# A change to a kernel

A Trainium2 kernel in raw Bass. Each change is traced through the code before it is run; then its result is given, and at the end why.

## The inputs

From the reference program:

~~~python
D_MODEL = 1024
BATCH = 1
SEQ = 1024
DEPTH = 1
CTX_LEN = 256
GRID_W = 64
D_F = D_MODEL // 2
N_FG = 4
FG = D_F // N_FG
D_M = D_MODEL // 2
N_H = 4
DH = D_M // N_H
CHUNK = 64
CONV_K = 3
N_GATE_KINDS = 4
FORGET_BIAS_LO = 3.0
FORGET_BIAS_HI = 6.0
N_BRANCH = 2
N_EXPERTS = 16
CAP_FACTOR = 2
D_FF_E = D_MODEL
EPS = 1e-6
OFF_F = 0
OFF_QK = OFF_F + D_F
OFF_V = OFF_QK + 2 * D_M
OFF_O = OFF_V + D_M
OFF_G = OFF_O + D_M
OFF_BR = OFF_G + N_GATE_KINDS * N_H
IN_COLS = OFF_BR + N_BRANCH * D_MODEL
D_G = D_MODEL // 4
N_GROUPS = 5
D_MIX = N_GROUPS * D_G
N_SUB = 4
HEAD_DIM = D_G // N_SUB
CONV_A = 3
CONV_D = 31
CHUNK_2 = 128
POOL_WINDOWS = (2, 4, 8, 16)
MEM_LEN = 256
LN_EPS = 1e-5
DEEPNORM_ALPHA = (2.0 * DEPTH) ** 0.25
DEEPNORM_BETA = (8.0 * DEPTH) ** -0.25
SPLIT_SIZES = (D_G, D_G, D_G, D_G, D_G, D_G, D_G, D_G, D_G, D_MIX)
D_IN = sum(SPLIT_SIZES)
SPLIT_OFFSETS = tuple(int(o) for o in np.cumsum(SPLIT_SIZES)[:-1])
_drawn_inputs = setup_inputs
def setup_inputs(seed=0):
    out = dict(first_inputs(seed))
    for name, value in second_inputs(seed + 1).items():
        if name != "x":
            out[name + "_2"] = value
    return out
def setup_inputs(seed=0):
    import zlib
    import numpy as np
    out = dict(_drawn_inputs(seed))
    spreads = {}
    factors = {'ctx': 7.316,
     'c_ctx': 6.714,
     'b_ada': 3.637,
     'g_norm1': 8.0,
     'g_norm2': 8.0,
     'g_final': 2.789,
     'mem_2': 4.315,
     'sg_ln_g_2': 29.144,
     'sg_ln_b_2': 29.714,
     'sg_b_2': 19.687,
     'pool_scale_2': 15.641,
     'cc_dw_b_2': 28.062,
     'cc_ln_g_2': 54.871,
     'cc_ln_b_2': 51.183,
     'w_kv_2': 3.981}
    for name, (base, spread) in spreads.items():
        noise = np.random.default_rng([zlib.crc32(name.encode()), seed]).standard_normal(out[name].shape)
        drawn = base * np.exp(spread * noise) if base else spread * noise
        out[name] = __import__('jax').numpy.asarray(drawn.astype(out[name].dtype))
    for name, factor in factors.items():
        out[name] = (out[name] * factor).astype(out[name].dtype)
    return out
~~~

## The kernel

This version passes the check below. Parts that the changes do not touch are left out, as marked.

~~~python
import math
import numpy as np
import concourse.bass as bass
from concourse import mybir
F32 = mybir.dt.float32
F32R = mybir.dt.float32r
U32 = mybir.dt.uint32
ALU = mybir.AluOpType
ACT = mybir.ActivationFunctionType
X = mybir.AxisListType.X
P = 128
D = 1024
KD = D // P
T = 1024
TT = T // P
# ... lines 16 to 30 left out
NE = 16
# ... lines 32 to 41 left out
QT_ = T // 4 + 1
# ... lines 43 to 51 left out
KINDS = {
# ... lines 53 to 59 left out
KIND_OF = {f"{what}_{kind}": kind for kind, names in KINDS.items() for what in names.split()}
KIND_OF |= {name: "evacuated" for name in "xm_ac xm_ctx gate_parts gate_rows v_rows xt_ac ot u aa_ac a5 pos qos memt k2 v2 lt vg yd yc apT xn_evac dg xa ba u2 xc q2".split()}
KIND_OF |= {name: "squares" for name in "squares squares2 squares3 csquares".split()}
KIND_OF |= {name: "scan_ac" for name in "dec e end".split()}
KIND_OF |= {name: "attention_ac" for name in "aexp csilu gsilu gh".split()}
KIND_OF |= {name: "step" for name in "ada_sum conv_sum cell_zero den norm1_rs norm2_rs norm3_rs af_max af_sum af_rs top_step g_stats g_aggr g_rs conv_a amax_raw arecip pool_step crs ln_step t2 mixb at x2t xr_ve".split()}
# ... lines 66 to 72 stand in the diff
class Signals:
    def __init__(self, nc):
# ... lines 75 to 83 left out
    def up(self, name, *event, by=1):
        kind = KIND_OF.get(name, name)
        value = self.now[kind] = self.now.get(kind, 0) + by
        if self.counting:
            self.values[(name, *event)] = self.values[name] = value
        return self.sem(name), by
    def landed(self, name, *event):
        return self.up(name, *event, by=16)
    def at(self, name, *event):
        if self.counting:
            return self.sem(name), 1
        return self.sem(name), self.values[(name, *event) if event else name]
class Banks:
    def __init__(self, at):
        self.at, self.of = at, {}
# ... lines 99 to 101 left out
    def take(self, fill, until, bank=None):
        if bank is None:
            bank = self.k % 8
            self.k += 1
        free, self.until[bank], self.of[fill] = self.until[bank], until, bank
        return bank, self.at(*free)
class Tensors:
    pass
def place(nc):
    t = Tensors()
    made = {}
    def sb(name, shape, dt=F32, at=None):
        nonlocal free
        size = 4 * math.prod(shape[1:])
        if at is None:
            at = free
        free = (at + size + 31) // 32 * 32
        made[name] = at
        return nc.alloc_sbuf_tensor_at(name, shape, dt, offset=at)
    free = (nc.sbuf_base + 31) // 32 * 32
    t.ident = sb("ident", [P, P])
    t.ones = sb("ones", [P, P])
# ... lines 124 to 133 left out
    t.ga1b = sb("ga1b", [P, D])
    t.ga2b = sb("ga2b", [P, D])
    t.mod1 = sb("mod1", [P, 4, KD])
    t.mod2 = sb("mod2", [P, 2, KD])
    t.small = sb("small", [P, 64])
    t.group_sum = sb("group_sum", [P, NE])
# ... lines 140 to 143 left out
    t.wslot = [sb(f"wslot{s}", [P, KD * 512]) for s in range(3)]
    slots = made["wslot0"]
    t.half = [t.wslot[n // 2][:, (n % 2) * 2048:(n % 2) * 2048 + 2048] for n in range(6)]
# ... lines 147 to 161 left out
    t.silu_pad = sb("silu_padded", [P, KD, 32])
# ... lines 163 to 169 stand in the diff
    t.cacc2 = sb("conv_acc_ctx", [P, NCTX])
# ... lines 171 to 178 left out
    t.dec_end = [sb(f"dec_end{d}", [P, NH, 1]) for d in range(2)]
# ... lines 180 to 185 stand in the diff
    xh = made["XT_hi"]
# ... lines 187 to 191 left out
    t.FTH = sb("FT_hi", [P, NH, T], F32R, at=slots + 2 * 16384)
# ... lines 193 to 199 stand in the diff
    behind_mg = free
    t.s1 = [sb(f"gate_f{n}", [P, 512]) for n in range(2)]
    t.tmp = [sb(f"attn_tmp{n}", [P, 512], at=None if n else behind_mg) for n in range(2)]
    t.wr = sb("w_router", [P, KD, 32])
# ... lines 204 to 207 left out
    t.af = sb("affinity", [P, 4, 64], at=made["params1"])
# ... lines 209 to 211 left out
    t.MH = sb("merged_hi", [P, KD, T], F32R, at=xh)
    t.ML = [sb(f"merged_lo{n}", [P, 4, T], F32R, at=a) for n, a in enumerate((mix, mg_b))]
    t.WH = [sb(f"w_out_hi{n}", [P, KD, 512], F32R, at=a) for n, a in enumerate((slots + 2 * 16384, mix + 16384))]
    t.WL = [sb(f"w_out_lo{n}", [P, KD, 512], F32R, at=slots + 16384 * n) for n in range(2)]
# ... lines 216 to 219 left out
    t.xm = sb("expert_x_mod", [P, KD, P])
    t.xh = sb("expert_xT_hi", [P, KD, P], F32R)
    t.xlo = sb("expert_xT_lo", [P, KD, P], F32R)
# ... lines 223 to 254 left out
    t.ln_mv = sb("ln_mv", [P, TT, 2])
    t.ln_sd = sb("ln_sd", [P, TT, 1])
    t.W1R = sb("w_out2_raw", [P, NMIX, 512], F32, at=w1)
    return t
def build(nc, A, C, out, scratch):
    t = place(nc)
    signals = Signals(nc)
    up, landed, at = signals.up, signals.landed, signals.at
    psum = [nc.alloc_psum_tensor(f"bank{b}", [P, BANK], F32) for b in range(8)]
    banks = Banks(at)
    take, bank_of = banks.take, banks.of
    rows_of = lambda ap: ap.rearrange("a (r p) -> (a r) p", p=P)
    row_of = lambda ap: ap.partition_broadcast(P).rearrange("p a n -> p (a n)")
    by_k = lambda ap: ap.rearrange("o (k p) n -> p (o k) n", p=P)
    w_ada, w_in, w_out, w_in2, w_out2 = (by_k(A[n]) for n in ("w_ada", "w_in", "w_out", "w_in_2", "w_out_2"))
    x_rows, ctx_rows = A["x"][0], A["ctx"][0]
    tile_of = lambda v, j: v[j * P:(j + 1) * P, :]
    xn_rows, x2_rows, xf_rows, ld_rows = (scratch[n] for n in ("xn", "x2", "xf", "ld"))
    out_rows = out.rearrange("b t n -> (b t) n")
    expert_w = A["experts"]
    as_cols = lambda s: s[:, :].rearrange("p (k n) -> p k n", k=KD)
    as_rows4 = lambda s: s.rearrange("p (k n) -> p k n", k=4)
    cols256 = lambda s: s.rearrange("p (k n) -> p k n", k=KD)
    halves = lambda n: slice(n * 512, (n + 1) * 512)
    blocks = lambda j: slice(j * P, (j + 1) * P)
# ... lines 280 to 299 left out
    MG = lambda k, cols: (MG_a if k < 4 else t.MG_b)[:, k % 4, cols]
    ML = lambda k, cols: t.ML[k // 4][:, k % 4, cols]
# ... lines 302 to 309 left out
    xn, junk2 = [t.FT[:, n, :] for n in range(3)], t.FT[:, 3, :]
# ... lines 311 to 315 left out
    af = t.af[:, :, :].rearrange("p j (h e) -> p j h e", h=2)[:, :, :, 0:NE]
    by_half = lambda v: v.rearrange("p (j h) a -> p j h a", h=2)
    LT = t.memory[:, :, :, :].rearrange("p a b n -> p (a b n)")
# ... lines 319 to 324 stand in the diff
    b2_raw = [t.half[0], t.half[1], t.half[4][:, 0:1024]]
    b2_at = lambda n: 2 if n == N_COLS + 2 else n % 2
    def b2_source(n):
        if n < N_COLS:
            return w_in2[:, :, 256 * B2_COLS[n]:256 * B2_COLS[n] + 256]
        k0, k1 = B2_ROWS[n - N_COLS]
# ... lines 331 to 351 left out
    XR = [t.XR_[:, j, :] for j in range(TT - 1)] + [t.memory[:, :, :, :].rearrange("p a b n -> p (a b n)")]
    lnr = [t.ga1b, t.ga2b]
# ... lines 354 to 363 left out
    def sync_program(sp):
# ... lines 365 to 386 left out
        for n, c in enumerate((OFF_QK, OFF_QK + 512, OFF_V)):
            sp.wait_ge(*at("ada_filled", n))
            sp.dma_start(as_cols(t.wslot[n]), w_in[:, :, c:c + 512]).then_inc(*landed(f"wslot{n}", "qk" if n < 2 else "v"))
        sp.wait_ge(*at("rows_turned", 2, KD - 1))
        sp.dma_start(RS, C["reset"]).then_inc(*landed("reset"))
        sp.dma_start(t.ga1b[:, :], row_of(A["b_ada"][:, 2 * D:3 * D])).then_inc(*landed("b_ada_rows", 0))
        sp.dma_start(t.ga2b[:, :], row_of(A["b_ada"][:, 5 * D:6 * D])).then_inc(*landed("b_ada_rows", 1))
# ... lines 394 to 407 left out
        for n in range(4):
            if n > 1:
                sp.wait_ge(*at("ada_half", n - 2))
            part, k0 = n // 2, 4 * (n % 2)
            sp.dma_start(ada_in_h[n % 2], w_ada[:, k0:k0 + 4, halves(4 + part)]).then_inc(*landed(f"ada_ring{n % 2}", n))
        sp.wait_ge(*at("ld_stored"))
        for d in range(2):
            sp.wait_ge(*at("qk_filled", 4 * d + 3, 768))
# ... lines 416 to 422 stand in the diff
        sp.wait_ge(*at("v_filled", NC - 1))
        sp.dma_start(as_cols(t.wslot[2]), w_in[:, :, OFF_O:OFF_O + 512]).then_inc(*landed("wslot2", "o"))
# ... lines 425 to 430 left out
        sp.dma_start(t.alt[:, :], C["alternating"]).then_inc(*landed("dft", 1))
        for n in range(12):
            if n > 1:
                sp.wait_ge(*at("ada_part", n - 2))
            sp.dma_start(ada_ring[n % 2], w_ada[:, :, 3 * D + 256 * n:3 * D + 256 * n + 256]).then_inc(*landed(f"ada_ring{n % 2}", 4 + n))
# ... lines 436 to 439 left out
        def branch_weights(name, tile):
            sp.dma_start(br_raw[name], A[f"branch_{name}"][tile, :, :].rearrange("p (k n) -> p k n", k=KD)).then_inc(*landed(f"half{BR[name]}", name, tile))
# ... lines 442 to 445 left out
        for tile in range(7):
            for m, name in enumerate("fm"):
                sp.wait_ge(*at("bg_filled", 2 * tile + 1, m))
# ... lines 449 to 457 stand in the diff
        for j in range(TT):
            sp.wait_ge(*at("x2", 1, j))
            sp.dma_start(tile_of(x2_rows, j), X2[:, j, :]).then_inc(*landed("x2_stored", j))
            if j > 0:
                sp.wait_ge(*at("xn", j - 1))
                sp.dma_start(tile_of(xn_rows, j - 1), xn[(j - 1) % 3]).then_inc(*landed(f"xn_stored{(j - 1) % 3}", j - 1))
        sp.wait_ge(*at("xn", TT - 1))
        sp.dma_start(tile_of(xn_rows, TT - 1), xn[(TT - 1) % 3]).then_inc(*landed(f"xn_stored{(TT - 1) % 3}", TT - 1))
        sp.wait_ge(*at("out_filled", 1, TT - 1))
        for n in range(N_UNITS):
            if n >= SLOTS:
                sp.wait_ge(*at("e_lo", n - SLOTS))
            sp.dma_start(t.half[n % SLOTS], expert_w[n // UNITS, n % UNITS, :, :]).then_inc(*landed(f"raw{n % SLOTS}", n))
# ... lines 471 to 473 left out
        sp.wait_ge(*at("scattered", NE - 1))
        for j in range(TT):
            sp.dma_start(XF[:, j, :], tile_of(x2_rows, j)).then_inc(*landed(f"rows{j}", "final"))
        for j in range(TT):
            sp.wait_ge(*at("xf", j))
            sp.dma_start(tile_of(xf_rows, j), XF[:, j, :]).then_inc(*landed("xf_stored", j))
        for n in range(2, N_COLS + 2):
            sp.wait_ge(*at("b2_filled", n - 2, 1, 1))
            sp.dma_start(b2_view(b2_raw, n), b2_source(n)).then_inc(*landed(f"b2_raw{n % 2}", n))
# ... lines 483 to 491 stand in the diff
            src, n = ((t.silu_rows, 16), (t.params1, 64), (t.params2, 72), (t.params3, 76))[i]
# ... lines 493 to 596 left out
                mm = pe.matmul(o, kw[d][:, h, :], t.V[:, c, h, :], start=True, stop=True)
            mm.then_inc(*up("added", s, d))
# ... lines 599 to 611 stand in the diff
        for bank in (0, 1, 4, 5):
            pe.wait_ge(*at(*banks.until[bank]))
# ... lines 614 to 661 left out
        for gi in range(NH):
# ... lines 663 to 666 left out
            for half in range(2):
                b, free = take(("u", gi, half), ("u", gi, half))
                pe.wait_ge(*free)
# ... lines 670 to 675 stand in the diff
        for j in range(16):
            mm = pe.matmul(psum[b][:, j:j + 1], ada_acc(j // 2)[:, blocks(j % 2)], t.ones[:, 0:1], start=True, stop=True)
# ... lines 678 to 696 left out
        b, free = take(("a5",), ("a5",))
# ... lines 698 to 718 left out
        for n in range(16):
            tile, half = n // 2, n % 2
            for m, name in enumerate("fm"):
# ... lines 722 to 725 left out
                product3(psum[b][:, :], br_hi[name], br_lo[name], 0, halves(half)).then_inc(*up("bg_filled", n, m))
            if half == 0:
                pe.wait_ge(*at("w_lo", "y", tile))
            for m, parts in enumerate((ft_parts, ot_parts)):
                b, free = take(("by", n, m), ("t1", n) if m == 0 else ("t2", n))
                pe.wait_ge(*free)
                for k in range(4):
# ... lines 733 to 735 left out
                    xh, xl = parts(k, halves(half))
                    pe.matmul(psum[b][:, :], wh, xh, start=k == 0, stop=False)
                    pe.matmul(psum[b][:, :], wh, xl, start=False, stop=False)
                    mm = pe.matmul(psum[b][:, :], wl, xh, start=False, stop=k == 3)
                mm.then_inc(*up("by_filled", n, m))
# ... lines 741 to 747 stand in the diff
                mm.then_inc(*up("xn_turned", j, half))
        def logits_part(half):
# ... lines 750 to 757 stand in the diff
                    k = 2 * g + n
                    mm = pe.matmul(psum[b][32 * g:32 * g + 32, :], t.wr[:, k, :], MG(k, halves(half)), start=n == 0, stop=n == 1, tile_position=(0, 32 * g))
            mm.then_inc(*up("lt_filled", half))
        for half in range(2):
            group = 1 if half else 4
            for j0 in range(0, TT, group):
# ... lines 764 to 768 left out
                for k in range(KD):
                    if j0 == 0:
                        pe.wait_ge(*at("wo_lo", half, k))
                        if half == 0:
                            pe.wait_ge(*at("ml", k))
                    for jj, bank in enumerate(taken):
                        js = blocks(j0 + jj)
                        pe.matmul(bank[:, :], t.MH[:, k, js], t.WH[half][:, k, :], start=k == 0, stop=False)
                        pe.matmul(bank[:, :], t.MH[:, k, js], t.WL[half][:, k, :], start=False, stop=False)
                        mm = pe.matmul(bank[:, :], ML(k, js), t.WH[half][:, k, :], start=False, stop=k == KD - 1)
# ... lines 779 to 781 left out
                    turn_rows(j0 - 2)
# ... lines 783 to 793 stand in the diff
        b, free = take(("at",), ("at",))
        pe.wait_ge(*free)
        for j in range(4):
            mm = pe.transpose(psum[b][0:64, blocks(j)], t.af[:, j, :], t.ident[:, :])
# ... lines 798 to 814 left out
        b, free = take(("top",), ("top",))
        pe.wait_ge(*free)
        pe.wait_ge(*at("top_list"))
# ... lines 818 to 826 left out
        for event in banks.until:
            pe.wait_ge(*at(*event))
# ... lines 829 to 835 stand in the diff
        def turn_hidden(e, half):
# ... lines 837 to 842 left out
        def expert_product(n, bank, x_hi, x_lo):
# ... lines 844 to 846 left out
            for k in range(4):
                kk = 4 * part + k
                pe.matmul(bank[:, :], x_hi[:, kk, :], t.e_hi[r][:, k, :], start=kk == 0, stop=False)
                pe.matmul(bank[:, :], x_hi[:, kk, :], t.e_lo[r][:, k, :], start=False, stop=False)
                mm = pe.matmul(bank[:, :], x_lo[:, kk, :], t.e_hi[r][:, k, :], start=False, stop=kk == KD - 1)
# ... lines 852 to 860 stand in the diff
                    expert_product(n, psum[u // 2], t.xh, t.xlo)
                    if u == 5:
                        turn_hidden(e, 0)
                    if u == 7 and e + 1 < NE:
# ... lines 865 to 933 left out
        b, free = take(("sgw",), ("wt",))
# ... lines 935 to 1042 left out
    def scalar_program(ac):
        filled = lambda *fill: psum[bank_of[fill]]
# ... lines 1045 to 1096 left out
        for c, n in SPANS:
            ac.wait_ge(*at("gates_filled", c))
            ac.activation(G[:, c:c + n], filled("gates", c)[0:16, 0:n], ACT.Identity, bias=t.bgates[:, 0:1]).then_inc(*up("gate_rows", c))
        ac.wait_ge(*at("gates_ve", "abs"))
        ac.activation(WA, WA, ACT.Exp, scale=-1.0).then_inc(*up("gates_ac", "exp"))
        ac.wait_ge(*at("gates_ac", "exp"))
        ac.activation(WA, WA, ACT.Ln, bias=1.0).then_inc(*up("gates_ac", "ln"))
# ... lines 1104 to 1106 left out
        ac.activation(M, M, ACT.Exp, scale=-1.0, bias=t.lnscale[:, 0:1]).then_inc(*up("gates_ac", "m"))
# ... lines 1108 to 1121 left out
        def value_rows(j):
            ac.wait_ge(*at("v_filled", j))
            ac.copy(t.V[:, j, :, 0:DH], filled("v", j)[:, :].rearrange("p (h n) -> p h n", h=NH)).then_inc(*up("v_rows", j))
        for j in range(NC - 4):
            value_rows(j)
        ac.wait_ge(*at("qk_silu", 7))
# ... lines 1128 to 1134 stand in the diff
                ac.wait_ge(*at("ld_x"))
            if s == 1:
# ... lines 1137 to 1160 left out
        def split_pair(hi, raw, name, event):
            ac.wait_ge(*at(f"half{raw}", name, event) if name in "fm" else at(f"half{raw}", name))
            ac.copy(cols256(t.half_r[hi]), cols256(t.half[raw])).then_inc(*up("w_hi", name, event))
# ... lines 1164 to 1187 left out
        for i in range(0, 8, 2):
            pair, nt = i // 4, i % 4
            ac.wait_ge(*at("aa_filled", i))
            ac.copy(AA[:, nt, 2 * pair:2 * pair + 2, :], filled("aa", i)[:, :].rearrange("p (g n) -> p g n", g=2)).then_inc(*up("aa_ac", i))
        ac.wait_ge(*at("a5_filled"))
        ac.copy(t.A5[:, :], filled("a5")[0:1, :]).then_inc(*up("a5"))
        ac.wait_ge(*at("folded", 3))
        for gi in range(NH):
# ... lines 1196 to 1198 left out
            ac.copy(pos[gi % 2], filled("po", gi)[:, 0:QT_]).then_inc(*up("pos", gi))
            ac.wait_ge(*at("qo_filled", gi))
            ac.copy(qos[gi % 2], filled("qo", gi)[:, 0:QT_]).then_inc(*up("qos", gi))
            if gi == 0:
                ac.wait_ge(*at("mod2_filled"))
            if gi < 2:
                ac.copy(t.OTH[:, gi, :], t.OT[:, gi, :]).then_inc(*up("ot_hi", gi))
            else:
                ac.copy(ot_gap(gi, 0, T), t.OT[:, gi, :].rearrange("p (a n) -> p a n", a=4)).then_inc(*up("ot_hi", gi))
        ac.wait_ge(*at("qe_filled", 3))
        for gi in range(NH):
            ac.wait_ge(*at("ft", gi))
            ac.copy(t.FTH[:, gi, :], t.FT[:, gi, :]).then_inc(*up("ft_hi", gi))
        for n in range(16):
            for m, (name, dst) in enumerate((("f", t.s1[n % 2][:, :]), ("m", s2[n % 2]))):
                if n > 1:
                    ac.wait_ge(*at("merged", n - 2))
                ac.wait_ge(*at("bg_filled", n, m))
                ac.activation(dst, filled("bg", n, m)[:, :], ACT.Sigmoid).then_inc(*up("bg", n, m))
                if n % 2 and n < 15:
# ... lines 1219 to 1228 stand in the diff
            if j:
                ac.wait_ge(*at("squares2", j - 1))
            ac.activation(junk2, X2[:, j, :], ACT.Square, accum_out=t.small[:, j:j + 1]).then_inc(*up("squares2", j))
# ... lines 1232 to 1246 stand in the diff
        for j in range(TT):
            if j > 0:
                norm2(j - 1)
            if j > 1:
# ... lines 1251 to 1262 stand in the diff
        ac.dma_start(w_kv, by_k(A["w_kv_2"])).then_inc(*landed("w_kv"))
        ac.wait_ge(*at("af_sub"))
        ac.activation(af, af, ACT.Exp).then_inc(*up("af_exp"))
        def split_unit(n):
            r = n % SLOTS
            ac.wait_ge(*at(f"raw{r}", n))
            if n >= SLOTS:
                ac.wait_ge(*at("e_used", n - SLOTS))
            ac.copy(t.e_hi[r][:, :, :], e_raw[r]).then_inc(*up("e_hi", n))
# ... lines 1272 to 1275 left out
        for k2 in range(4):
            ac.wait_ge(*at("mem_turned", k2))
            ac.copy(memT[:, 2 * k2:2 * k2 + 2, :], filled("memt", k2)[:, :].rearrange("p (k n) -> p k n", k=2)).then_inc(*up("memt", k2))
        for tile in range(2):
            ac.wait_ge(*at("k2_filled", tile))
            ac.copy(t.K2T[:, tile, :], filled("k2", tile)[:, 0:MEM]).then_inc(*up("k2", tile))
        for m in range(2):
            ac.wait_ge(*at("v2_filled", m))
            ac.copy(t.V2[:, m, :], filled("v2", m)[:, 0:DG]).then_inc(*up("v2", m))
# ... lines 1285 to 1298 stand in the diff
                ac.wait_ge(*at("e_used", UNITS * e - 1))
            turned = psum[6 + half][:, :].rearrange("p (k n) -> p k n", k=4)
            ac.copy(t.hid_hi[:, 4 * half:4 * half + 4, :], turned).then_inc(*up("hid_hi", e, half))
        ac.wait_ge(*at("logits"))
        for n in range(3):
            ac.wait_ge(*at(f"xn_stored{n}"))
        ac.wait_ge(*at("top", "tokens"))
        split_x(0)
        for e in range(NE):
            for u in range(UNITS):
                if UNITS * e + u + AHEAD < N_UNITS:
                    split_unit(UNITS * e + u + AHEAD)
                if u in (1, 5):
                    half = u // 4
                    ac.wait_ge(*at("e_used", UNITS * e + u))
# ... lines 1314 to 1468 left out
    def vector_program(ve):
        filled = lambda *fill: psum[bank_of[fill]]
        def settle(ins, name, *event):
            ins.then_inc(*up(name, *event))
            ve.wait_ge(*at(name, *event))
# ... lines 1474 to 1504 left out
        for u in range(4):
# ... lines 1506 to 1514 left out
            scale = t.mod1[:, 0::2, ks]
# ... lines 1516 to 1553 left out
        def ada_half(n, ring, slot, acc, first_part):
            part, k0 = n // 2, 4 * (n % 2)
# ... lines 1556 to 1565 left out
        for tile in range(8):
# ... lines 1567 to 1592 left out
            if tile == 4:
                ve.wait_ge(*at("packed_turned"))
# ... lines 1595 to 1608 stand in the diff
            outputs = s >= 2
            for d in range(2):
# ... lines 1611 to 1660 left out
        for j in range(TT):
# ... lines 1662 to 1664 left out
            ve.wait_ge(*at("xh", j))
            js = slice(NCTX + j * P, NCTX + j * P + P)
            ve.tensor_tensor(t.XL_all[:, :, js], t.XT[:, :, js], t.XH[:, :, blocks(j)].bitcast(F32), ALU.subtract).then_inc(*up("xl", j))
# ... lines 1668 to 1671 left out
        def fold(gi):
# ... lines 1673 to 1675 left out
            ve.tensor_tensor(UO[:, gi, 1:512], t.uT[:, gi, 1:512], t.uT[:, gi, T - 1:512:-1], ALU.subtract).then_inc(*up("folded", gi))
        for n in range(5, 12):
            ada_part(n)
# ... lines 1679 to 1684 stand in the diff
        ve.scalar_tensor_tensor(t.mod2[:, 0, :], t.mod2[:, 0, :], 1.0, t.col1[:, 8:16], ALU.add, ALU.mult).then_inc(*up("mod2", "scale"))
        for n in range(2):
            ve.wait_ge(*at("ga2_filled", n))
            ve.tensor_tensor(t.ga2b[:, halves(n)], filled("ga2", n)[:, :], t.ga2b[:, halves(n)], ALU.add).then_inc(*up("ga2", n))
        def split_branch(name, tile):
            ve.wait_ge(*at("w_hi", name, tile))
            ve.tensor_tensor(br_lo[name], br_raw[name], br_hi[name].bitcast(F32), ALU.subtract).then_inc(*up("w_lo", name, tile))
# ... lines 1692 to 1697 left out
        def split_scan_out(h):
# ... lines 1699 to 1701 left out
            ve.tensor_tensor(by4(t.OTL), by4(t.OT), hi.bitcast(F32), ALU.subtract).then_inc(*up("ot_lo", h))
        ve.wait_ge(*at("aa_ve"))
        ve.wait_ge(*at("a5_filled"))
        for gi in range(NH):
# ... lines 1706 to 1711 left out
            ve.tensor_tensor(diff_p, even, pos[gi % 2], ALU.subtract).then_inc(*up("diff_p", gi))
# ... lines 1713 to 1721 left out
            ve.tensor_tensor(t.FT[:, gi, 2 * q + 1:3 * q], diff_p[:, 1:q], diff_q[:, 1:q], ALU.subtract).then_inc(*up("ft", gi))
# ... lines 1723 to 1725 left out
        for gi in range(NH):
# ... lines 1727 to 1733 stand in the diff
            ve.wait_ge(*at("bg", n, 1))
            ve.wait_ge(*at("by_filled", n, 0))
# ... lines 1736 to 1752 stand in the diff
            ve.wait_ge(*at("norm2_sd", j))
            settle(ve.reciprocal(t.small[:, 48 + j:49 + j], t.small[:, 32 + j:33 + j]), "norm2_rs", j)
            if j > 2:
# ... lines 1756 to 1766 stand in the diff
                    split_w_out(1, j)
                ve.wait_ge(*at("out_filled", half, j))
                ve.wait_ge(*at(f"rows{j}", "again"))
                settle(ve.tensor_tensor(t.tmp[j % 2][:, :], filled("out", half, j)[:, :], t.ga1b[:, halves(half)], ALU.mult), "x2t", half, j)
                o = X2[:, j, halves(half)]
                ve.tensor_tensor(o, o, t.tmp[j % 2][:, :], ALU.add).then_inc(*up("x2", half, j))
# ... lines 1773 to 1778 stand in the diff
        settle(ve.tensor_reduce(top.rearrange("p j h a -> p j (h a)"), lg, X, ALU.max), "af_max")
        ve.tensor_tensor(af, lg, top.to_broadcast([P, 4, 2, NE]), ALU.subtract).then_inc(*up("af_sub"))
        ve.wait_ge(*at("af_exp"))
        settle(ve.tensor_reduce(total.rearrange("p j h a -> p j (h a)"), af, X, ALU.add), "af_sum")
        settle(ve.reciprocal(total, total), "af_rs")
        ve.tensor_tensor(af, af, total.to_broadcast([P, 4, 2, NE]), ALU.mult).then_inc(*up("af"))
        ve.wait_ge(*at("af_turned"))
        settle(ve.tensor_copy(AT, filled("at")[0:64, :]), "at")
# ... lines 1787 to 1795 left out
        ve.tensor_scalar(t.idx_r[:, :], t.idx[:, ::-1], 512.0, None, ALU.add).then_inc(*up("top_list"))
# ... lines 1797 to 1802 left out
        ve.tensor_tensor(t.weight_of[:, :], first(0), other, ALU.max).then_inc(*up("top", "weights"))
        settle(ve.tensor_tensor(stays, first(0), other, ALU.is_ge), "top_step", CAP, 1)
        settle(ve.tensor_tensor(apart, first(1), t.pick[:, 3, :], ALU.subtract), "top_step", CAP, 2)
        settle(ve.tensor_tensor(apart, apart, stays, ALU.mult), "top_step", CAP, 3)
        ve.tensor_tensor(t.token_of[:, :], apart, t.pick[:, 3, :], ALU.add).then_inc(*up("top", "tokens"))
        def split_unit(n):
            r = n % SLOTS
# ... lines 1810 to 1817 stand in the diff
            ks = slice(4 * half, 4 * half + 4)
            ve.tensor_tensor(t.hid_lo[:, ks, :], turned, t.hid_hi[:, ks, :].bitcast(F32), ALU.subtract).then_inc(*up("hid_lo", e, half))
# ... lines 1820 to 1822 left out
        for e in range(NE):
            for u in range(UNITS):
                if UNITS * e + u + AHEAD < N_UNITS:
                    split_unit(UNITS * e + u + AHEAD)
                if u in (3, 7):
                    half = u // 4
                    ve.wait_ge(*at("e_used", UNITS * e + u))
# ... lines 1830 to 1832 left out
                    ve.tensor_tensor(t.hid[:, halves(half)], psum[u // 2][:, :], t.silu[:, half, :], ALU.mult).then_inc(*up("hid", e, half))
# ... lines 1834 to 1839 left out
                if u in (10, 11):
                    half = u - 10
                    ve.wait_ge(*at("e_used", UNITS * e + u))
# ... lines 1843 to 2006 left out
        for c in range(2 * len(GATED)):
# ... lines 2008 to 2019 left out
            ve.tensor_tensor(GL(tile, hs), tm[m], t.GH[:, tile, hs].bitcast(F32), ALU.subtract).then_inc(*up("gl", c))
# ... lines 2021 to 2030 left out
        for half in range(2):
            hs = halves(half)
            for j in range(TT):
# ... lines 2034 to 2037 left out
                if half == 0:
                    if j < 5:
                        ks = slice(2 * j, 2 * j + 2)
                        ve.wait_ge(*at("w1_hi", j))
                        ve.tensor_tensor(t.W1L[:, ks, :], t.W1R[:, ks, :], t.W1H[:, ks, :].bitcast(F32), ALU.subtract).then_inc(*up("w1_lo", j))
                    continue
# ... lines 2044 to 2056 stand in the diff
        po.memset(t.ones[:, :], 1.0).then_inc(*up("ones"))
        po.wait_ge(*at("rows_turned", 2, KD - 1))
# ... lines 2059 to 2066 left out
        po.wait_ge(*at("ada_half", 3))
        po.wait_ge(*at("packed"))
        po.memset(t.H[:, :, :], 0.0).then_inc(*up("h_zero"))
        po.wait_ge(*at("mask"))
# ... lines 2071 to 2077 stand in the diff
                if s > 2:
                    po.wait_ge(*at("num", s - 1, d, 1))
# ... lines 2080 to 2086 left out
        po.wait_ge(*at("top", "tokens"))
# ... lines 2088 to 2111 left out
            po.tensor_tensor(XR[j], XR[j], lnr[1][:, :], ALU.add).then_inc(*up("ln_po", j))
# ... lines 2113 to 2122 left out
INPUTS = [
# ... lines 2124 to 2128 left out
def constants():
# ... lines 2130 to 2152 left out
    group_sum = np.zeros((P, NE), np.float32)
    group_sum[np.arange(P), np.arange(P) % 32 % NE] = np.where(np.arange(P) % 32 < NE, 1.0, 0.0)
    return {
        "group_sum": group_sum,
# ... lines 2157 to 2163 stand in the diff
    by_k = lambda w: w[0].reshape(NE, KD, P, D)
    cut = lambda w, part, half: by_k(w)[:, 4 * part:4 * part + 4, :, 512 * half:512 * half + 512].transpose(0, 2, 1, 3).reshape(NE, P, 2048)
    units = [cut(w, part, half) for half in range(2) for w in (w_gate, w_up) for part in range(2)]
    units += [cut(w_down, part, half) for part in range(2) for half in range(2)]
    return np.ascontiguousarray(np.stack(units, 1))
# ... lines 2169 to 2173 left out
def kernel(**inputs):
# ... lines 2175 to 2183 left out
    aps = {k: nc.dram_tensor(k, a.shape, mybir.dt.from_np(a.dtype), kind="ExternalInput").ap() for k, a in arrays.items()}
    A = {k: aps[f"in_{k}"] for k in (*INPUTS, "w_gates", "branch_f", "branch_m", "branch_y", "experts")}
# ... lines 2186 to 2192 left out
~~~

## The check

Each version is built for the chip and then run in the instruction-level simulator with its race detector on. The run must end, and the outputs must be finite and agree with the reference within bounds. A version can fail by a data race, a semaphore race, a deadlock, NaN or inf, wrong values, a read of memory that it has not written, or a refusal by the build. The simulator fills memory that was never written with NaN and refuses most reads of bytes that still belong to an earlier tile.

## Change 1, to the kernel above

~~~diff
--- before.py
+++ after.py
@@ -66,7 +66,7 @@
 KIND_OF |= {name: "modulation" for name in "rows_scaled xt_ve xm_ve columns ada_rows mod1 ada_half ada_part ga1 ga2 mod2".split()}
 KIND_OF |= {name: "scan_ve" for name in "kw p h cell h_gated".split()}
 KIND_OF |= {name: "fourier_ve" for name in "folded aa_ve diff_p diff_q ft".split()}
-KIND_OF |= {name: "router_ve" for name in "af_sub af top_list top".split()}
+KIND_OF |= {name: "router_ve" for name in "lt_ve xn_ve af_sub af top_list top".split()}
 KIND_OF |= {name: "attention_ve" for name in "amax ap aout ccent cvar_evac cnorm gm gl".split()}
 KIND_OF |= {name: "gating_ve" for name in "sgw wt vn_ve ca ya yb".split()}
 KIND_OF |= {name: "zeroed" for name in "silu_pad_zero wg_pad gates_zeroed pads_zeroed h_zero ones ones_col b2_zeros".split()}
@@ -163,7 +163,6 @@
     free = behind_v
     t.COL = sb("COL", [P, NC, 32])
     behind_lstm = free
-    t.acc_ga1 = sb("ada_acc_ga1", [P, D])
     t.grid = [sb(f"grid{i}", [P, (ROWS + 2) * (GRID_W + 2)]) for i in range(2)]
     t.gctx = [sb(f"gctx{i}", [P, NCTX + 2]) for i in range(2)]
     t.cacc = sb("conv_acc", [P, T])
@@ -180,6 +179,7 @@
     t.em = [sb(f"em{d}", [P, NH, P]) for d in range(2)]
     t.qd = [sb(f"qd{d}", [P, NH, P]) for d in range(2)]
     t.den = [sb(f"den{d}", [P, NH, 1]) for d in range(2)]
+    t.acc_ga1 = sb("ada_acc_ga1", [P, D])
     t.OT = sb("OT", [P, NH, T], at=behind_h)
     t.FT = sb("FT", [P, NH, T])
     t.XH = sb("XT_hi", [P, KD, T], F32R)
@@ -193,7 +193,7 @@
     t.OTH = sb("OT_hi", [P, 2, T], F32R, at=slots + 16384)
     t.uT = sb("uT", [P, NH, T], at=behind_xh)
     t.cs = sb("dft_channels", [P, 2 * P])
-    t.alt = sb("alternating", [1, 512])
+    t.alt = sb("alternating", [1, QT_])
     t.A5 = sb("along_channels_512", [1, NH * P])
     t.MG_b = sb("merged_b", [P, 4, T], at=behind_xh)
     mg_b = behind_xh
@@ -319,6 +319,7 @@
     e_raw = [as_rows4(t.half[r]) for r in range(6)]
     UNITS, SLOTS, AHEAD = 12, 6, 4
     N_UNITS = NE * UNITS
+    x_pieces = lambda e: ((0, 4), (4, KD)) if e == 0 else ((0, KD),)
     B2_COLS = (8, 7, 6, 0, 1, 2, 3, 4, 5, 13, 9, 10, 11, 12)
     B2_ROWS = ((0, 4), (4, 8), (8, 10))
     N_COLS = len(B2_COLS)
@@ -416,7 +417,6 @@
             sp.dma_start(ld_x[d], ld_rows[4 * d:4 * d + 4, NCTX:TA].partition_broadcast(P)).then_inc(*landed("ld_x", d))
         sp.wait_ge(*at("conv", 7))
         sp.wait_ge(*at("qk_silu", 7))
-        sp.wait_ge(*at("ga1_filled", 1))
         for d in range(2):
             sp.dma_start(t.ld_ctx[d][:, :, :], ld_rows[4 * d:4 * d + 4, 0:NCTX].partition_broadcast(P)).then_inc(*landed("ld_ctx", d))
         sp.dma_start(t.maskt[:, :, :], C["mask"]).then_inc(*landed("mask"))
@@ -449,9 +449,9 @@
                 branch_weights(name, tile + 1)
             sp.wait_ge(*at("by_filled", 2 * tile + 1, 1))
             branch_weights("y", tile + 1)
-        for half, event in enumerate((("bg_filled", 15, 1), ("by_filled", 15, 1))):
+        for half, k0, k1, event in ((0, 0, 4, ("bg_filled", 15, 0)), (0, 4, KD, ("bg_filled", 15, 1)), (1, 0, KD, ("by_filled", 15, 1))):
             sp.wait_ge(*at(*event))
-            sp.dma_start(as_cols(t.wslot[half]), w_out[:, :, halves(half)]).then_inc(*landed(f"wslot{half}", "out"))
+            sp.dma_start(as_cols(t.wslot[half])[:, k0:k1, :], w_out[:, k0:k1, halves(half)]).then_inc(*landed(f"wslot{half}", "out", k0))
         sp.wait_ge(*at("merged", 15))
         for j in range(TT):
             sp.dma_start(X2[:, j, :], tile_of(x_rows, j)).then_inc(*landed(f"rows{j}", "again"))
@@ -483,9 +483,12 @@
         sp.wait_ge(*at("gl"))
         sp.dma_start(b2_view(b2_raw, N_COLS + 2), b2_source(N_COLS + 2)).then_inc(*landed("b2_raw2", N_COLS + 2))
         sp.dma_start(t.W1R[:, :, :], w_out2[:, :, 512:1024]).then_inc(*landed("w_out2_half"))
-        for j in range(TT):
-            sp.wait_ge(*(at("ln_ve") if j == TT - 1 else at("ln_po", j)))
+        for j in range(TT - 1):
+            sp.wait_ge(*at("ln_po", j))
             sp.dma_start(tile_of(out_rows, j), XR[j]).then_inc(*landed("out_stored", j))
+        for half in range(2):
+            sp.wait_ge(*at("ln_ve", half))
+            sp.dma_start(tile_of(out_rows, TT - 1)[:, halves(half)], XR[TT - 1][:, halves(half)]).then_inc(*landed("out_stored", TT - 1, half))
         sp.wait_ge(*at("out_stored"))
     def tensor_program(pe):
         def turn_params(i):
@@ -599,13 +602,6 @@
         pe.wait_ge(*at("wslot2", "v"))
         for j in range(NC - 4):
             value_rows(j)
-            if j == 2:
-                pe.wait_ge(*at("ada_half", 3))
-                pe.wait_ge(*at("ones"))
-                for n in range(2):
-                    b, free = take(("ga1", n), ("ga1", n))
-                    pe.wait_ge(*free)
-                    pe.matmul(psum[b][:, :], t.ones[:, :], t.acc_ga1[:, halves(n)], start=True, stop=True).then_inc(*up("ga1_filled", n))
         pe.wait_ge(*at("ones_col"))
         pe.wait_ge(*at("v_rows", 1))
         pe.wait_ge(*at("qk_silu", 7))
@@ -670,6 +666,12 @@
                 if gi == 0:
                     pe.wait_ge(*at("xl", 4 * half + 3))
                 product3(psum[b][:, :], cols256(t.half_r[2 + n]), cols256(t.half_r[n]), (gi % 2) * P, halves(half)).then_inc(*up("u_filled", gi, half))
+        pe.wait_ge(*at("ada_half", 3))
+        pe.wait_ge(*at("ones"))
+        for n in range(2):
+            b, free = take(("ga1", n), ("ga1", n))
+            pe.wait_ge(*free)
+            pe.matmul(psum[b][:, :], t.ones[:, :], t.acc_ga1[:, halves(n)], start=True, stop=True).then_inc(*up("ga1_filled", n))
         b, free = take(("mod2",), ("mod2", "cols"))
         pe.wait_ge(*free)
         pe.wait_ge(*at("ada_part", 7))
@@ -741,7 +743,7 @@
         def turn_rows(j):
             pe.wait_ge(*at("xn", j))
             for half in range(2):
-                b, free = take(("xn", j, half), ("xn_evac", j, half))
+                b, free = take(("xn", j, half), ("xn_evac", j, half) if (j, half) != (TT - 1, 1) else ("xn_ve",))
                 pe.wait_ge(*free)
                 for k in range(4):
                     mm = pe.transpose(psum[b][:, blocks(k)], xn[j % 3][:, blocks(4 * half + k)], t.ident[:, :])
@@ -750,8 +752,10 @@
             if half == 0:
                 pe.wait_ge(*at("w_router"))
                 pe.wait_ge(*at("wr_pad"))
-            pe.wait_ge(*at("xn_evac", 4 * half + 3, 1))
-            b, free = take(("lt", half), ("lt", half))
+            pe.wait_ge(*at("xn_evac", 4 * half + 3, 1 - half))
+            if half:
+                pe.wait_ge(*at("xn_ve"))
+            b, free = take(("lt", half), ("lt",) if half else ("lt_ve",))
             pe.wait_ge(*free)
             for n in range(2):
                 for g in range(4):
@@ -783,11 +787,14 @@
         turn_rows(TT - 2)
         logits_part(0)
         turn_rows(TT - 1)
-        logits_part(1)
         b, free = take(("logits",), ("af_sub",))
         pe.wait_ge(*free)
+        logits_bank = b
         for j in range(TT):
-            pe.wait_ge(*at("lt", j // 4))
+            if j == 4:
+                logits_part(1)
+            pe.wait_ge(*at("lt" if j > 3 else "lt_ve"))
+            b = logits_bank
             mm = pe.matmul(psum[b][:, j * NE:(j + 1) * NE], LT[:, blocks(j)], t.group_sum[:, :], start=True, stop=True)
         mm.then_inc(*up("logits"))
         pe.wait_ge(*at("af"))
@@ -829,7 +836,7 @@
         def turn_x(e):
             pe.wait_ge(*at("gathered", e))
             if e:
-                pe.wait_ge(*at("x_mod", e - 1))
+                pe.wait_ge(*at("x_mod", e - 1, KD))
             for kk in range(KD):
                 mm = pe.transpose(psum[4 + kk // 4][:, blocks(kk % 4)], t.xs[:, blocks(kk)], t.ident[:, :])
             mm.then_inc(*up("x_turned", e))
@@ -852,9 +859,10 @@
             mm.then_inc(*up("e_used", n))
         turn_x(0)
         for e in range(NE):
-            pe.wait_ge(*at("x_lo", e))
             for u in range(UNITS):
                 n = UNITS * e + u
+                if u < len(x_pieces(e)):
+                    pe.wait_ge(*at("x_lo", e, x_pieces(e)[u][1]))
                 if u < 8:
                     if u % 4 == 2 and e:
                         pe.wait_ge(*at("y", e - 1, u // 4))
@@ -1128,7 +1136,6 @@
         ac.wait_ge(*at("ld_ctx"))
         ac.wait_ge(*at("col"))
         ac.wait_ge(*at("conv", 7))
-        ac.wait_ge(*at("ga1_filled", 1))
         for s in range(STEPS):
             outputs = s >= 2
             if s == 2:
@@ -1219,10 +1226,11 @@
                     split_branch(name, n // 2 + 1)
             if n % 2 and n < 15:
                 split_branch("y", n // 2 + 1)
-        ac.wait_ge(*at("merged", 15))
-        ac.dma_start(t.wr[:, :, 0:NE], by_k(A["w_router"])).then_inc(*landed("w_router"))
+        def split_merged(k):
+            ac.wait_ge(*at("merged", 2 * k + 1))
+            ac.copy(t.MH[:, k, :], MG(k, slice(0, T))).then_inc(*up("mh", k))
         def split_w_out(half, k):
-            ac.wait_ge(*at(f"wslot{half}", "out"))
+            ac.wait_ge(*at(f"wslot{half}", "out", 0 if half else k // 4 * 4))
             ac.copy(t.WH[half][:, k, :], as_cols(t.wslot[half])[:, k, :]).then_inc(*up("wo_hi", half, k))
         def norm2(j):
             ac.wait_ge(*at("x2", 1, j))
@@ -1232,15 +1240,21 @@
             ac.wait_ge(*at("norm2_ms", j))
             ac.activation(t.small[:, 32 + j:33 + j], t.small[:, 16 + j:17 + j], ACT.Sqrt).then_inc(*up("norm2_sd", j))
         def turn_rows(j):
-            for half in range(2):
+            for half in range(1 if j == TT - 1 else 2):
                 ac.wait_ge(*at("xn_turned", j, half))
                 for k in range(4):
                     kk = 4 * half + k
                     ins = ac.activation(MG(kk, blocks(j)), filled("xn", j, half)[:, blocks(k)], ACT.Identity, scale=t.mod2[:, 0, kk:kk + 1], bias=t.mod2[:, 1, kk:kk + 1])
                 ins.then_inc(*up("xn_evac", j, half))
-        for k in range(KD):
+        split_merged(0)
+        split_merged(1)
+        ac.wait_ge(*at("by_filled", 15, 0))
+        split_w_out(0, 0)
+        split_w_out(0, 1)
+        for k in range(2, KD):
+            split_merged(k)
             split_w_out(0, k)
-            ac.copy(t.MH[:, k, :], MG(k, slice(0, T))).then_inc(*up("mh", k))
+        ac.dma_start(t.wr[:, :, 0:NE], by_k(A["w_router"])).then_inc(*landed("w_router"))
         for j in range(TT):
             split_w_out(1, j)
         ac.wait_ge(*at("mod2", "scale"))
@@ -1251,12 +1265,9 @@
                 turn_rows(j - 2)
         norm2(TT - 1)
         turn_rows(TT - 2)
-        def evacuate_logits(half):
-            ac.wait_ge(*at("lt_filled", half))
-            ac.copy(LT[:, halves(half)], filled("lt", half)[:, :]).then_inc(*up("lt", half))
         turn_rows(TT - 1)
-        evacuate_logits(0)
-        evacuate_logits(1)
+        ac.wait_ge(*at("lt_filled", 1))
+        ac.copy(LT[:, halves(1)], filled("lt", 1)[:, :]).then_inc(*up("lt"))
         ac.wait_ge(*at("x2_stored"))
         ac.wait_ge(*at("xn", TT - 1))
         ac.dma_start(mem_rows, A["mem_2"].rearrange("b (m p) n -> p (b m) n", p=P)).then_inc(*landed("mem"))
@@ -1285,14 +1296,15 @@
         def split_x(e):
             ac.wait_ge(*at("x_turned", e))
             if e:
-                ac.wait_ge(*at("x_lo", e - 1))
-            for kk in range(KD):
-                ins = ac.activation(t.xm[:, kk, :], psum[4 + kk // 4][:, blocks(kk % 4)], ACT.Identity, scale=t.mod2[:, 0, kk:kk + 1], bias=t.mod2[:, 1, kk:kk + 1])
-            ins.then_inc(*up("x_mod", e))
-            ac.wait_ge(*at("x_mod", e))
-            if e:
-                ac.wait_ge(*at("e_used", UNITS * (e - 1) + 7))
-            ac.copy(t.xh[:, :, :], t.xm[:, :, :]).then_inc(*up("x_hi", e))
+                ac.wait_ge(*at("x_lo", e - 1, KD))
+            for k0, k1 in x_pieces(e):
+                for kk in range(k0, k1):
+                    ins = ac.activation(t.xm[:, kk, :], psum[4 + kk // 4][:, blocks(kk % 4)], ACT.Identity, scale=t.mod2[:, 0, kk:kk + 1], bias=t.mod2[:, 1, kk:kk + 1])
+                ins.then_inc(*up("x_mod", e, k1))
+                ac.wait_ge(*at("x_mod", e, k1))
+                if e:
+                    ac.wait_ge(*at("e_used", UNITS * (e - 1) + 7))
+                ac.copy(t.xh[:, k0:k1, :], t.xm[:, k0:k1, :]).then_inc(*up("x_hi", e, k1))
         def split_hidden(e, half):
             ac.wait_ge(*at("hid_turned", e, half))
             if e:
@@ -1595,14 +1607,8 @@
                 ve.tensor_copy(t.COL[:, :, :], filled("col")[:, 0:32 * NC].rearrange("p (c r) -> p c r", r=32)).then_inc(*up("col"))
             if tile >= 4:
                 ada_half(tile - 4, ada_in_h, tile % 2, t.acc_ga1, 0)
-            if tile == 7:
-                ve.wait_ge(*at("b_ada_rows"))
-                for n in range(2):
-                    ve.wait_ge(*at("ga1_filled", n))
-                    ve.tensor_tensor(t.ga1b[:, halves(n)], filled("ga1", n)[:, :], t.ga1b[:, halves(n)], ALU.add).then_inc(*up("ga1", n))
         ve.wait_ge(*at("qk_silu", 7))
         ve.wait_ge(*at("conv", 7))
-        ve.wait_ge(*at("ga1_filled", 1))
         settle(ve.memset(t.CS[:, :, :, :], 0.0), "cell_zero")
         ve.wait_ge(*at("h_zero"))
         for s in range(STEPS):
@@ -1679,6 +1685,10 @@
         ve.memset(UO[:, :, 0:1], 0.0)
         for gi in range(NH):
             fold(gi)
+        ve.wait_ge(*at("b_ada_rows"))
+        for n in range(2):
+            ve.wait_ge(*at("ga1_filled", n))
+            ve.tensor_tensor(t.ga1b[:, halves(n)], filled("ga1", n)[:, :], t.ga1b[:, halves(n)], ALU.add).then_inc(*up("ga1", n))
         ve.wait_ge(*at("mod2_filled"))
         ve.tensor_tensor(t.mod2[:, 1, :], filled("mod2")[:, 0:8], t.col1[:, 40:48], ALU.add)
         settle(ve.tensor_tensor(t.mod2[:, 0, :], filled("mod2")[:, 8:16], t.col1[:, 48:56], ALU.add), "mod2", "cols")
@@ -1727,7 +1737,17 @@
             ve.wait_ge(*at("ft_hi", gi))
             ve.tensor_tensor(t.FTL[:, gi, :], t.FT[:, gi, :], t.FTH[:, gi, :].bitcast(F32), ALU.subtract).then_inc(*up("ft_lo", gi))
         split_scan_out(3)
+        def split_merged(k):
+            ve.wait_ge(*at("mh", k))
+            every = slice(0, T)
+            ve.tensor_tensor(ML(k, every), MG(k, every), t.MH[:, k, :].bitcast(F32), ALU.subtract).then_inc(*up("ml", k))
+        def split_w_out(half, k):
+            ve.wait_ge(*at("wo_hi", half, k))
+            ve.tensor_tensor(t.WL[half][:, k, :], as_cols(t.wslot[half])[:, k, :], t.WH[half][:, k, :].bitcast(F32), ALU.subtract).then_inc(*up("wo_lo", half, k))
         for n in range(16):
+            if n == 15:
+                split_merged(0)
+                split_merged(1)
             a, b = t.s1[n % 2][:, :], s2[n % 2]
             if n % 2 and n < 15:
                 split_branch("f", n // 2 + 1)
@@ -1736,17 +1756,19 @@
             ve.tensor_tensor(a, filled("by", n, 0)[:, :], a, ALU.mult).then_inc(*up("t1", n))
             if n % 2 and n < 15:
                 split_branch("m", n // 2 + 1)
+            if n == 15:
+                split_w_out(0, 0)
+                split_w_out(0, 1)
             ve.wait_ge(*at("by_filled", n, 1))
             settle(ve.tensor_tensor(b, filled("by", n, 1)[:, :], b, ALU.mult), "t2", n)
             ve.tensor_tensor(MG(n // 2, halves(n % 2)), a, b, ALU.add).then_inc(*up("merged", n))
             if n % 2 and n < 15:
                 split_branch("y", n // 2 + 1)
-        ve.wait_ge(*at("merged", 15))
+        for k in range(2, KD):
+            split_merged(k)
+            split_w_out(0, k)
         ve.memset(t.wr[:, :, NE:32], 0.0).then_inc(*up("wr_pad"))
         ve.memset(t.af[:, :, :], 0.0)
-        def split_w_out(half, k):
-            ve.wait_ge(*at("wo_hi", half, k))
-            ve.tensor_tensor(t.WL[half][:, k, :], as_cols(t.wslot[half])[:, k, :], t.WH[half][:, k, :].bitcast(F32), ALU.subtract).then_inc(*up("wo_lo", half, k))
         def norm2(j):
             ve.wait_ge(*at("squares2", j))
             ve.tensor_scalar(t.small[:, 16 + j:17 + j], t.small[:, j:j + 1], 1.0 / D, EPS, ALU.mult, ALU.add).then_inc(*up("norm2_ms", j))
@@ -1756,11 +1778,6 @@
                 ve.wait_ge(*at(f"xn_stored{j % 3}", j - 3))
                 ve.wait_ge(*at("xn_turned", j - 3, 1))
             ve.tensor_scalar(xn[j % 3], X2[:, j, :], t.small[:, 48 + j:49 + j], None, ALU.mult).then_inc(*up("xn", j))
-        for k in range(KD):
-            split_w_out(0, k)
-            ve.wait_ge(*at("mh", k))
-            every = slice(0, T)
-            ve.tensor_tensor(ML(k, every), MG(k, every), t.MH[:, k, :].bitcast(F32), ALU.subtract).then_inc(*up("ml", k))
         for half in range(2):
             for j in range(TT):
                 if half == 0:
@@ -1773,6 +1790,13 @@
                 if half and j > 0:
                     norm2(j - 1)
         norm2(TT - 1)
+        ve.wait_ge(*at("lt_filled", 0))
+        ve.tensor_copy(LT[:, halves(0)], filled("lt", 0)[:, :]).then_inc(*up("lt_ve"))
+        ve.wait_ge(*at("mod2", "scale"))
+        ve.wait_ge(*at("xn_turned", TT - 1, 1))
+        for k in range(4):
+            ins = ve.tensor_scalar(MG(4 + k, blocks(TT - 1)), filled("xn", TT - 1, 1)[:, blocks(k)], t.mod2[:, 0, 4 + k:5 + k], t.mod2[:, 1, 4 + k:5 + k], ALU.mult, ALU.add)
+        ins.then_inc(*up("xn_ve"))
         ve.wait_ge(*at("logits"))
         lg = filled("logits")[:, 0:TT * NE].rearrange("p (h j e) -> p j h e", h=2, e=NE)
         top, total = (by_half(t.red[:, n, :, :]) for n in range(2))
@@ -1810,8 +1834,9 @@
             ve.wait_ge(*at("e_hi", n))
             ve.tensor_tensor(t.e_lo[r][:, :, :], e_raw[r], t.e_hi[r][:, :, :].bitcast(F32), ALU.subtract).then_inc(*up("e_lo", n))
         def split_x(e):
-            ve.wait_ge(*at("x_hi", e))
-            ve.tensor_tensor(t.xlo[:, :, :], t.xm[:, :, :], t.xh[:, :, :].bitcast(F32), ALU.subtract).then_inc(*up("x_lo", e))
+            for k0, k1 in x_pieces(e):
+                ve.wait_ge(*at("x_hi", e, k1))
+                ve.tensor_tensor(t.xlo[:, k0:k1, :], t.xm[:, k0:k1, :], t.xh[:, k0:k1, :].bitcast(F32), ALU.subtract).then_inc(*up("x_lo", e, k1))
         def split_hidden(e, half):
             ve.wait_ge(*at("hid_hi", e, half))
             turned = psum[6 + half][:, :].rearrange("p (k n) -> p k n", k=4)
@@ -2044,13 +2069,19 @@
                 settle(ins, "ln_step", j, 0)
                 settle(ve.bn_aggr(t.ln_mv[:, j, :], t.ln_stats[:, j, :, :].rearrange("p a b -> p (a b)")), "ln_step", j, 1)
                 ve.tensor_scalar(t.ln_sd[:, j, :], t.ln_mv[:, j, 1:2], LN_EPS, None, ALU.add).then_inc(*up("ln_ms", j))
+                if j == TT - 1:
+                    ve.wait_ge(*at("ln_rows"))
+                    settle(ve.scalar_tensor_tensor(XR[j], XR[j], t.ln_mv[:, j, 0:1], lnr[0][:, :], ALU.subtract, ALU.mult), "ln_mul", j)
                 ve.wait_ge(*at("ln_sd", j))
                 settle(ve.reciprocal(t.ln_sd[:, j, :], t.ln_sd[:, j, :]), "ln_step", j, 2)
+                if j == TT - 1:
+                    break
                 settle(ve.tensor_scalar(XR[j], XR[j], t.ln_mv[:, j, 0:1], t.ln_sd[:, j, :], ALU.subtract, ALU.mult), "ln_step", j, 3)
                 ve.wait_ge(*at("ln_rows"))
                 ve.tensor_tensor(XR[j], XR[j], lnr[0][:, :], ALU.mult).then_inc(*up("ln_mul", j))
-        ve.wait_ge(*at("ln_mul", TT - 1))
-        ve.tensor_tensor(XR[TT - 1], XR[TT - 1], lnr[1][:, :], ALU.add).then_inc(*up("ln_ve"))
+        for half in range(2):
+            o = XR[TT - 1][:, halves(half)]
+            ve.scalar_tensor_tensor(o, o, t.ln_sd[:, TT - 1, :], lnr[1][:, halves(half)], ALU.mult, ALU.add).then_inc(*up("ln_ve", half))
     def pool_program(po):
         po.memset(t.silu_pad[:, :, :], 0.0).then_inc(*up("silu_pad_zero"))
         po.memset(t.wg[:, :, 16:32], 0.0).then_inc(*up("wg_pad"))
@@ -2071,7 +2102,6 @@
         po.wait_ge(*at("ld_x"))
         po.wait_ge(*at("conv", 7))
         po.wait_ge(*at("qk_silu", 7))
-        po.wait_ge(*at("ga1_filled", 1))
         for s in range(2, STEPS):
             for d in range(2):
                 cx = chunk_at(s, d) - 2
@@ -2157,7 +2187,7 @@
         "ident": np.eye(P, dtype=np.float32), "mask": tri, "sel": sel, "reset": reset,
         "dft_channels": channels.astype(np.float32), "dft_cos": np.cos(angt).astype(np.float32),
         "dft_sin": np.sin(angt).astype(np.float32),
-        "alternating": np.where(n % 2 == 0, 1.0, -1.0).astype(np.float32)[None, :],
+        "alternating": np.where(n % 2 == 0, 1.0, -1.0).astype(np.float32)[None, :QT_],
         "tril": np.tril(np.ones((P, P), np.float32)), "pool_fix": fix, "pool_inv": inv,
     }
 def expert_units(w_gate, w_up, w_down):
~~~

### Trace

1. Hunks in order.
 - `KIND_OF`: `lt_ve` and `xn_ve` join `router_ve`.
 - `acc_ga1` is allocated after `den`, no longer behind `behind_lstm`. `alt` shrinks to `QT_` = 257 columns, with its constant.
 - `x_pieces` is new. Expert 0 is split into k ranges 0-4 and 4-8.
 - sync: the `ga1_filled` wait goes. The `w_out` load becomes three DMAs, two of them on `wslot0`. The last output row tile is stored in halves.
 - tensor: the ga1 matmuls move behind the `u` products. `xn(7,1)` is released by `xn_ve`, `lt(0)` by `lt_ve`. `logits` takes its bank before `logits_part(1)`. `x_lo` waits are per piece.
 - scalar: `split_merged` and `split_w_out(0, k)` start earlier. It evacuates only `lt(1)` and skips `xn(7,1)`. `split_x` goes by pieces.
 - vector: ga1 additions move. The merged and w_out splits start inside n = 15. It takes over `lt(0)` and `xn(7,1)`. The last layer norm is reordered.
 - pool: the `ga1_filled` wait goes.

2. ga1 block. PE waits `at("ada_half", 3)` and `at("ones")`, then fills two banks released by `("ga1", n)`. Vector adds them after the folds and does not need a later PE result to get there, so no cycle appears. The matching waits in sync, scalar, vector and pool are all removed together. Does OT, FT or XH cover the new place? `t.OT` starts at `behind_h`, whose definition is left out. That remains open and carries no weight.

3. Merged splits. `t.MH` lies at `XT_hi`, which the `bg` products may read. Scalar reaches `split_merged(0)` only after the sigmoid loop has waited `at("bg_filled", 15, 1)`, the last such product. `split_merged(k)` waits `merged(2k+1)`: 1 for k = 0, 9 for k = 4, 15 for k = 7, so both halves of MG(k) are written. Vector's `ML(k)` waits `mh(k)`. The base `mix` of `ML[0]` is in left-out lines.

4. Is `WH[0]` written while `FTH` is read? Both lie at `slots + 2 * 16384`, and each is 16384 bytes. `ft_parts` is read for m = 0, and `by_filled(15, 0)` completes with the last of it. Scalar has `ac.wait_ge(*at("by_filled", 15, 0))` before `split_w_out(0, 0)`, which closes it. The `w_router` DMA lost its own wait, but it follows `split_merged(7)`, which waits `merged(15)`.

5. Deadlock at n = 15? Vector waits `mh(0)` and `mh(1)`. Scalar gives those after `bg_filled(15, 1)`, which needs no vector work beyond n = 13. Vector then does `t1(15)`, then waits `wo_hi(0,0)` and `wo_hi(0,1)`, which need `by_filled(15,0)` and the first DMA. Neither needs `merged(15)`. Closed.

6. The `wslot0` DMAs. Trips of the new sync loop:
 - (0, 0, 4): waits `bg_filled(15,0)`, loads k 0-3, `landed("wslot0", "out", 0)`. If the semaphore stood at V, the recorded value is V + 16.
 - (0, 4, 8): waits `bg_filled(15,1)`, loads k 4-7, `landed("wslot0", "out", 4)`, value V + 32.
 - (1, 0, 8): waits `by_filled(15,1)`, on `wslot1`, value one step of 16.
 Scalar waits `at("wslot0", "out", k // 4 * 4)`: V + 16 for k = 0..3, V + 32 for k = 4..7.

7. Is V + 16 reached only by the first DMA? Nothing in the sync program waits for the first to land before it issues the second; the only wait between is a PE event, `bg_filled(15,1)`. One product3 separates the two PE events, which is not an order on the DMA. Scalar's wait for V + 16 comes after `by_filled(15,0)`, later in PE order than `bg_filled(15,1)`, so the second DMA can be in flight when the wait is examined. Same issuing queue gives no help: the Trainium skill's "DMA: Bandwidth & Descriptors" says completion is not FIFO per issuing engine, and that two DMAs in flight on one semaphore can satisfy an earlier threshold with the later one's increments. Increments of the k 4-7 DMA can meet the V + 16 wait while part of k 0-3 is missing.

8. Does anything else order the first DMA before that wait? `split_w_out(0, 0)` on scalar reads `as_cols(t.wslot[0])[:, 0, :]` straight after it. `split_merged(0)` and `split_merged(1)` concern MG, and `by_filled` concerns PE. Vector's `WL` goes through `wo_hi`. No printed line supplies the order. The other shared DMA counters printed, such as `ld_x`, `ld_ctx`, `x2_stored` and `b_ada_rows`, are waited on only at their final count. Rings such as `ada_ring{n%2}` issue again only behind a consumer's event. The new wait on `("out", 0)` differs from both.

9. Router. `logits_part(0)` waits `xn_evac(3,1)`. PE turns row tile 7, takes the logits bank, and fills columns for j = 0..3 behind `lt_ve`. At j = 4 `logits_part(1)` waits `xn_evac(7,0)` and `xn_ve`. Vector gives `lt_ve` after `lt_filled(0)`, issued before `turn_rows(7)`, then waits `xn_turned(7,1)`. No cycle. The `lt(1)` bank is the next in rotation, different from `logits_bank`, and `b = logits_bank` restores it. The `tensor_scalar` has one PSUM tensor and two fp32 [P, 1] scalars, and scale then bias matches scalar's activation. `router_ve` rises only on vector. Closed.

10. Expert 0. PE at u = 0 waits `x_lo(0, 4)`, at u = 1 `x_lo(0, 8)`. The order of `expert_units` puts part 0 first and part 1 second, so kk 0-3 then 4-7. For e > 0 there is one piece with end KD, and the names `x_lo(e-1, KD)` and `x_mod(e-1, KD)` exist. These counters rise in one engine's order.

11. Final norm, j = 7: (x − mean)·g is settled, the reciprocal is settled, then ·rstd + bias per half gives the same expression. The stores wait `ln_ve(0)` and `ln_ve(1)`; `at("out_stored")` takes the final count, so sharing is harmless there. `alt` at 257 columns matches the `0:QT_` evacuations; its reads are left out.

12. Weighing. The printed fault is the intermediate wait on `wslot0`: two unordered DMAs add to one semaphore, and the wait for V + 16 can be met by either. The missing order exists in the program whatever the timing, so a race detector has it to find. The possible read of unlanded weights is its consequence. The placements of `acc_ga1` and `mix` remain unseen. The forecast is a semaphore race at `ac.wait_ge(*at("wslot0", "out", 0))`.

Verdict before the run: it fails with a semaphore race (chance of passing: 24 in 100).

### Result

The version failed with a semaphore race.

~~~text
SemaphoreRace: Activation (I-9454) waits for semaphore $120 wslot0 >= 32, which can be met by SP (I-14577) (incremented it to 32) and also by SP (I-14579) (incremented it to 48): on hardware the wait may pass after either.
~~~

## Trying a fix

Steps 6 and 7 found this fault: "$120 wslot0 >= 32" is scalar's `at("wslot0", "out", 0)`, V being 16. SP I-14577 is the k 0-3 DMA raising it to 32, I-14579 the k 4-7 DMA raising it to 48. The second DMA must wait for the first to land; issuing it then needs no new semaphore and leaves the split load intact.

~~~diff
--- before.py
+++ after.py
@@ -452,4 +452,6 @@
         for half, k0, k1, event in ((0, 0, 4, ("bg_filled", 15, 0)), (0, 4, KD, ("bg_filled", 15, 1)), (1, 0, KD, ("by_filled", 15, 1))):
             sp.wait_ge(*at(*event))
+            if k0:
+                sp.wait_ge(*at("wslot0", "out", 0))
             sp.dma_start(as_cols(t.wslot[half])[:, k0:k1, :], w_out[:, k0:k1, halves(half)]).then_inc(*landed(f"wslot{half}", "out", k0))
         sp.wait_ge(*at("merged", 15))
~~~

Only the trip with `k0` = 4 waits, for 32, which the preceding trip's DMA supplies by itself, so no cycle forms. Every increment towards 48 then follows the 16 that both waits for 32 counted. No count or address changes. A hidden fault may remain: `ML[0]` at `mix` is now written before `by_filled(15, 1)`, and the places of `mix` and `acc_ga1` rest on left-out lines. That keeps some doubt, but passing is likelier. Chance of passing: 82 in 100.

The patched version passed the check.

The pass confirms that ordering the second `wslot0` DMA behind the first removes the race; the patched version was not run on a chip. The patch cures the fault, but gives up the overlap of the two loads, and sync reaches its later DMAs only after the first has landed. A semaphore for each piece, with scalar's wait changed to match, would keep that overlap. The forecast's doubt about `mix` and `acc_ga1` rests on left-out lines.

## Why change 1 failed

A wait for a count below the last, on a semaphore that several DMAs raise, is sound only when the increments that it does not count come after it, or after those that it does count. Before the change, one DMA filled `t.wslot[0]` with `w_out` and scalar waited for its full count, so no second load was in flight on that semaphore.

The rule rests on the DMA page of the Trainium skill: up to 16 engines finish independently, and two DMAs in flight on one semaphore let a threshold pass early, observed on trn2 with stale partitions. So a chip could read unlanded `w_out` weights too (not run).

The trace in hindsight. The forecast was right. Step 7 decided it, on the counts of step 6, and step 8 closed off any other order before the first copy. One clause of step 9 is false, without effect on the forecast: `logits_part` assigns its own local `b`, so `b = logits_bank` restores nothing; the outer `b` already holds that bank. Step 2 rested partly on left-out lines: where `behind_h` lies. Step 3 left the base `mix` open, and step 11 the reads of `alt`. The patched version leaves those places as they stand in change 1, so its pass in the simulator settles them for this check only. The trace named no second fault.

To carry over. When one load is split into several DMAs so a consumer can start on the first part, check whether they share a semaphore and whether any wait targets a value below the last while both may be in flight; a compute event between the issues orders the second load's increments only if it comes after that wait or after the first load has landed.
